# A change to a kernel

A Trainium2 kernel in Tile. Each change is traced through the code before it is run; then its result is given, and at the end why.

## The inputs

From the reference program:

~~~python
D_MODEL = 1024
BATCH = 1
SEQ = 128
DEPTH = 1
DEC_BATCH = 1
DEC_SEQ = 512
PAST_LEN = 256
GRID_W = 64
CHUNK = 128
N_RET_HEADS = 4
RET_DK = D_MODEL // 8
RET_DV = D_MODEL // 4
RET_QK = N_RET_HEADS * RET_DK
RET_V = N_RET_HEADS * RET_DV
N_SG_GROUPS = 4
SG_WIDTH = D_MODEL
SG_GROUP = SG_WIDTH // N_SG_GROUPS
D_FF = ((8 * D_MODEL // 3 + 127) // 128) * 128
N_MOD = 9
ROPE_THETA = 10000.0
EPS = 1e-6
IN_SIZES = (RET_QK, RET_QK, RET_V, RET_V, SG_WIDTH, SG_WIDTH, 2 * D_MODEL)
IN_WIDTH = sum(IN_SIZES)
IN_SPLITS = tuple(int(s) for s in np.cumsum(IN_SIZES)[:-1])
kernel_name = "hybrid_retention_gmlp_diffusion_step"
_first_inputs = setup_inputs
_narrow_inputs = setup_inputs
~~~

The reference program's inputs, by name, type and shape:

~~~text
x_prompt: float32 [1, 128, 1024]
x_sample: float32 [1, 512, 1024]
state_ret_fwd: float32 [1, 1, 4, 128, 256]
state_ret_bwd: float32 [1, 1, 4, 128, 256]
c: float32 [1, 1024]
c_ctx: float32 [1024]
w_ada: float32 [1, 1024, 9216]
b_ada: float32 [1, 9216]
g_norm: float32 [1, 6, 1024]
w_ffn1_in: float32 [1, 1024, 5632]
w_ffn1_out: float32 [1, 2816, 1024]
w_in: float32 [1, 1024, 7168]
ret_decay_logit: float32 [1, 2, 4]
g_ret: float32 [1, 1024]
w_ret_br: float32 [1, 1024, 1024]
g_sg: float32 [1, 1024]
b_sg: float32 [1, 1024]
w_sp: float32 [1, 4, 128, 128]
b_sp: float32 [1, 4, 128]
w_sg_br: float32 [1, 1024, 1024]
w_out: float32 [1, 1024, 1024]
w_ffn2_in: float32 [1, 1024, 5632]
w_ffn2_out: float32 [1, 2816, 1024]
~~~

## The kernel

This version passes the check below. Parts that the changes do not touch are left out, as marked.

~~~python
from collections import deque
from contextlib import ExitStack
import numpy as np
import concourse.bass as bass
import concourse.tile as tile
from concourse import mybir
from concourse._compat import with_exitstack
F32 = mybir.dt.float32
F32R = mybir.dt.float32r
I32 = mybir.dt.int32
BF16 = mybir.dt.bfloat16
AF = mybir.ActivationFunctionType
# ... lines 13 to 15 left out
KT = 8
T = 640
HT = T // 2
# ... lines 19 to 27 left out
NAHEAD = 5
# ... lines 29 to 31 left out
COLS = {"A": (0, NA), "B": (NA, T)}
GROUPS = {"A": ((0, NA, 0),), "B": ((NA, LAT, 0), (LAT, T, 1))}
@with_exitstack
def hybrid_kernel(ctx, tc, xT, wada, smalls, win1, wout1, wgrp, wmix, win2, wout2,
# ... lines 36 to 39 left out
    const = ctx.enter_context(tc.tile_pool(name="const", bufs=1))
    ring = ctx.enter_context(tc.tile_pool(name="ring", bufs=1))
    stat = ctx.enter_context(tc.tile_pool(name="stat", bufs=1))
    nrm = ctx.enter_context(tc.tile_pool(name="nrm", bufs=1))
    pm = ctx.enter_context(tc.tile_pool(name="pm", bufs=5, space=PSUM))
    px = ctx.enter_context(tc.tile_pool(name="px", bufs=3, space=PSUM))
    dram = ctx.enter_context(tc.tile_pool(name="dram", bufs=1, space=bass.MemoryType.DRAM))
    V, A, G, PE, SP = nc.vector, nc.scalar, nc.gpsimd, nc.tensor, nc.sync
# ... lines 48 to 50 left out
    def plain(ap, w, j, where=None):
        steps.append(("plain", len(src), w, j, where))
        last.append(len(steps) - 1)
        src.append((ap, w))
    def seven(apa, apb):
        for n in range(7):
            steps.append(("seven", len(src), n))
# ... lines 58 to 112 left out
                raw = ring.tile([P, KT * P], F32, tag="raw", name=f"raw{i}", bufs=RAW)
# ... lines 114 to 123 left out
    def ring_pair(name):
        owners.append([])
        return [ring.tile([P, KT * P], F32R, tag="w" + x, name=f"w{x}{name}", bufs=RING) for x in ("hi", "lo")]
    def half_slot(i, w):
# ... lines 128 to 132 left out
        owners[-1].append(i)
        return [x[:, o:o + w].rearrange("p (k j) -> p k j", j=P) for x in pair]
    S7 = {"add": (None, "V", "V", None, "V", None, "V"), "lo": ("V", "V", "V", "G", "V", "G", "V")}
    def do_add(i):
# ... lines 137 to 144 left out
        def add(dst, x, y):
            ENG[S7["add"][n]].tensor_tensor(dst, x, y, op=ALU.add)
# ... lines 147 to 149 left out
        elif n == 1:
            s = state["s1"] = add(state["sv"].tile([P, 512], F32, tag="s1", name=f"s1_{i}", bufs=1), a21, a22)
        elif n == 2:
            s = state["s2"] = add(state["sv"].tile([P, 512], F32, tag="s2", name=f"s2_{i}", bufs=1), state["s1"], a11)
# ... lines 154 to 159 left out
        else:
            s = add(a12, a12, state["s2"])
            del raws[r], raws[r + 1]
        parts_[i] = s.rearrange("p (k j) -> p k j", j=P)
    def do_hi(i):
# ... lines 165 to 167 left out
        else:
# ... lines 169 to 172 left out
            elif where is None:
                state["half"] = None
                hi, lo = map(view, ring_pair(i))
                owners[-1].append(i)
# ... lines 177 to 183 left out
    def do_lo(i, eng=None):
        kind, *_, n = steps[i]
        hi, lo = wts[i]
        eng = ENG[S7["lo"][n]] if kind == "seven" else eng or state["eng"] or (V if i % 2 else G)
# ... lines 188 to 222 left out
    def take(ahead=2, eng=None):
        i = state["use"]
        state["use"] += 1
        stream(i + 1 + ahead, eng)
        return wts.pop(i)
# ... lines 228 to 237 left out
    mods = const.tile([P, 2, 72], F32, name="mods")
# ... lines 239 to 248 left out
    F0 = stat.tile([P, KT, T], F32, name="F0")
    f1_cm = tc.tile_pool(name="pf1", bufs=1)
    F1 = f1_cm.__enter__().tile([P, KT, T], F32, name="F1")
# ... lines 252 to 258 left out
    HH = stat.tile([P, KT, T], F32R, name="HH")
    HL = stat.tile([P, KT, T], F32R, name="HL")
    xscr = dram.tile([P, KT, T], F32, name="xscr")
    gscr = dram.tile([2, KT, P, T], F32, name="gscr")
# ... lines 263 to 267 left out
        V.tensor_scalar(v, src, scale, EPS, op0=ALU.mult, op1=ALU.add)
# ... lines 269 to 274 left out
    def mm3(ps, w, h, ks, c0, c1, kk0=0, start=None, stop=None):
# ... lines 276 to 290 left out
    class Norm:
# ... lines 292 to 306 left out
        def add(self, sq, eng):
            if eng is PE:
                self.terms.append(sq)
            else:
                eng.tensor_tensor(self.acc, self.acc, sq, op=ALU.add)
        def colsum(self, cs=None):
# ... lines 313 to 315 left out
            self.R = cs
# ... lines 317 to 320 left out
        def rsqrt(self):
            nb = self.n // P
            self.rs = self.pool.tile([P, 4], F32, tag="rs", name=f"rs{self.tag}", bufs=2)[:, :nb]
            newton_rsqrt(self.pool, self.rs, self.R[:, 0:nb * P].rearrange("p (b j) -> p b j", j=P)[:, :, 0], 1.0 / 1024, self.tag)
        def spread(self):
            for b in range(self.n // P):
                PE.matmul(self.R[:, b * P:(b + 1) * P], lhsT=self.rs[:, b:b + 1].to_broadcast([P, P]), rhs=ident, start=True, stop=True)
    def ntmp(pool, n, name):
        return pool.tile([P, NA], F32, tag="ntmp", name=name, bufs=5)[:, :n]
    def h_pre(pool, part, R, X, k, si, mi, tag, act=False):
        c0, c1 = COLS[part]
        t = ntmp(pool, c1 - c0, f"ht{tag}{part}{k}")
        hf = ntmp(pool, c1 - c0, f"hf{tag}{part}{k}")
        V.tensor_tensor(t, X[:, k, c0:c1], R[:, :c1 - c0], op=ALU.mult)
        for g0, g1, g in GROUPS[part]:
            s, m = sv[:, g, si, k:k + 1], mods[:, g, mi * KT + k:mi * KT + k + 1]
            A.activation(HH[:, k, g0:g1], t[:, g0 - c0:g1 - c0], AF.Identity, bias=m, scale=s)
            if act:
                A.activation(hf[:, g0 - c0:g1 - c0], t[:, g0 - c0:g1 - c0], AF.Identity, bias=m, scale=s)
            else:
                V.tensor_scalar(hf[:, g0 - c0:g1 - c0], t[:, g0 - c0:g1 - c0], s, m, op0=ALU.mult, op1=ALU.add)
        return hf
    def h_post(part, hf, k, eng):
        c0, c1 = COLS[part]
        eng.tensor_tensor(HL[:, k, c0:c1], hf, r32(HH[:, k, c0:c1]), op=ALU.subtract)
    def x_tile(pool, part, R, X, Y, k, si, tag):
        c0, c1 = COLS[part]
        t = ntmp(pool, c1 - c0, f"xt{tag}{part}{k}")
        V.tensor_tensor(t, Y[:, k, c0:c1], R[:, :c1 - c0], op=ALU.mult)
        for g0, g1, g in GROUPS[part]:
            V.scalar_tensor_tensor(X[:, k, g0:g1], t[:, g0 - c0:g1 - c0], sv[:, g, si, k:k + 1], X[:, k, g0:g1],
                                   op0=ALU.mult, op1=ALU.add)
        return t
    adas = {"dma": 0, "use": 0}
    def ada_load(upto):
        while adas["dma"] < min(upto, 72):
            d = adas["dma"]
# ... lines 358 to 361 left out
            SP.dma_start(wa, wada[ADA[d]])
            adas[d] = wa
            adas["dma"] += 1
    def ada_lat(t):
        jk = pa.tile([P, 1024], BF16, tag="junk", name=f"junk{t}", bufs=1)
        V.tensor_tensor_reduce(out=jk, in0=adas[t], in1=cb[:, 0, :], scale=1.0, scalar=0.0,
                               op0=ALU.mult, op1=ALU.add, accum_out=mods[:, 0, ADA[t]:ADA[t] + 1])
    def ada_ctx(t):
        jk = pa.tile([P, 1024], BF16, tag="junk", name=f"junkc{t}", bufs=1)
        V.tensor_tensor_reduce(out=jk, in0=adas[t], in1=cb[:, 1, :], scale=1.0, scalar=0.0,
                               op0=ALU.mult, op1=ALU.add, accum_out=mods[:, 1, ADA[t]:ADA[t] + 1])
    def ada_step(n):
        for _ in range(n):
            t = adas["use"]
# ... lines 376 to 379 left out
            ada_ctx(t)
            adas["use"] += 1
            if t % 8 == 7:
                mod_done(ADA[t] // 8)
    ADA = [c * 8 + k for k in range(8) for c in (1, 0)] + list(range(16, 72))
    NORM_OF = {1: 0, 2: 1, 4: 2, 5: 3, 7: 4, 8: 5}
    def mod_first(k, g):
        m = mods[:, g, 0:16].rearrange("p (c k) -> p c k", c=2)[:, :, k]
        V.tensor_tensor(m, m, bada_s[:, 0:16].rearrange("p (c k) -> p c k", c=2)[:, :, k], op=ALU.add)
        V.scalar_tensor_tensor(sv[:, g, 0, k:k + 1], mods[:, g, 8 + k:9 + k], 1.0, gn[:, 0, k:k + 1], op0=ALU.add, op1=ALU.mult)
    def mod_done(c):
        V.tensor_tensor(mods[:, :, c * 8:c * 8 + 8], mods[:, :, c * 8:c * 8 + 8],
                        bada_s[:, c * 8:c * 8 + 8].unsqueeze(1).to_broadcast([P, 2, 8]), op=ALU.add)
        if c in NORM_OF:
            i = NORM_OF[c]
            gb = gn[:, i, :].unsqueeze(1).to_broadcast([P, 2, KT])
            src = mods[:, :, c * 8:c * 8 + 8]
# ... lines 397 to 400 left out
    class Boundary:
        def __init__(self, X, Y, SRC, kt, accumulate, si, sn, mn, tag, spill=None, out=None, pre=()):
            self.X, self.Y, self.SRC, self.kt, self.accumulate = X, Y, SRC, kt, accumulate
# ... lines 404 to 432 left out
        def op_e(self, p, m):
            c0, c1 = COLS[p]
            y, ps = self.Y[:, m, c0:c1], self.t.pop(("m" + p, m))
# ... lines 436 to 439 left out
        def op_q(self, p, m):
            c0, c1 = COLS[p]
            self.t["q" + p, m] = self.n1[p].square(self.Y[:, m, c0:c1])
# ... lines 443 to 452 left out
        def op_x(self, p, k):
            self.t["x" + p, k] = x_tile(nrm, p, self.n1[p].R, self.X, self.Y, k, self.si, self.tag)
# ... lines 455 to 459 left out
        def op_o(self, p, k=None, single=False):
# ... lines 461 to 463 left out
            else:
                k0 = k if single else k - 1
                SP.dma_start(self.out[:, k0:k + 1, c0:c1], self.X[:, k0:k + 1, c0:c1])
# ... lines 467 to 475 left out
        def op_h(self, p, k, eng):
            self.t["h" + p, k] = h_pre(nrm, p, self.n2[p].R, self.X, k, self.sn, self.mn, self.tag, eng is A)
        def op_l(self, p, k, eng):
            h_post(p, self.t.pop(("h" + p, k)), k, eng)
        def op_z(self, p, k):
            for g0, g1, g in GROUPS[p]:
                y = self.Y[:, k, g0:g1]
                A.activation(y, y, AF.Copy, scale=sv[:, g, self.si, k:k + 1])
        def op_r(self, p):
            c0, c1 = COLS[p]
            r = self.t["r" + p] = self.n1[p].acc
            A.copy(r, self.n1[p].R[:, :c1 - c0])
        def op_g(self, p, k, eng):
            c0, c1 = COLS[p]
            y = self.Y[:, k, c0:c1]
            eng.tensor_tensor(y, y, self.n1[p].R[:, :c1 - c0] if eng is V else self.t["r" + p], op=ALU.mult)
        def op_f(self, p, k, eng):
            x = self.X[:, k, slice(*COLS[p])]
            eng.tensor_tensor(x, x, self.Y[:, k, slice(*COLS[p])], op=ALU.add)
    ENG = {"V": V, "G": G, "A": A, "P": PE, "s": True}
    H = (HH, HL)
    nb = T - NA
    def psum(name):
        return pm.tile([P, 512], F32, tag="pm", name=name)
    def ffn(opener, Y, tag, lead, bgs, parts, defer=False):
# ... lines 501 to 507 left out
        def blockB(f, j, w, later=False, free=False):
            psB = (px if free else pm).tile([P, 512], F32, tag="px" if free else "pm", name=f"pB{tag}{f}")
            def one():
                mm3(psB[:, 0:nb], w[0], H, range(KT), NA, T)
            def two():
                mm3(psB[:, nb:2 * nb], w[1], H, range(KT), NA, T)
                evac(f, j, "B", psB[:, :nb], psB[:, nb:2 * nb])
# ... lines 515 to 519 left out
        for p, (f0, f1) in enumerate(parts):
# ... lines 521 to 531 left out
            while f < f1:
                pair = []
                for ab in "ab":
                    if lead:
                        pair.append(lead.pop(0))
                    else:
                        w, ps = take(), psum(f"p{ab}{tag}{f}")
                        mm3(ps[:, :NA], w, H, range(KT), 0, NA)
                        pair.append((w, ps))
# ... lines 541 to 549 left out
            if p < len(parts) - 1:
                for m in range(KT):
                    w = take()
                    for part in "AB":
# ... lines 554 to 556 left out
                        if p == 0:
                            A.copy(Y[:, m, c0:c1], ps[:, :c1 - c0])
                        else:
                            V.tensor_tensor(Y[:, m, c0:c1], Y[:, m, c0:c1], ps[:, :c1 - c0], op=ALU.add)
                    bgs(1)
        return f1 - f0, HID, deferred
    def right_forms(pool, h, TH, TL, tag):
# ... lines 564 to 567 left out
        def make(k):
# ... lines 569 to 574 left out
            def form(n, f, to, x, y, eng):
                def go():
# ... lines 577 to 584 left out
                    late.append(lambda: V.tensor_tensor(tl[n][:, k, :], t[to], r32(th[n][:, k, :]), op=ALU.subtract))
# ... lines 586 to 591 left out
        todo.append(lambda: late.popleft()())
        right = [(lambda k, n=n: (th[n][:, k, :], tl[n][:, k, :])) for n in range(4)]
        at = lambda kk, c: lambda k: (hh[:, kk + k, c * HT:(c + 1) * HT], hl[:, kk + k, c * HT:(c + 1) * HT])
        return [at(0, 0), right[0], right[1], at(q, 0), right[2], right[3], at(q, 1)], todo
    def pair7(name, forms, out):
        X, Yb, Z = {}, {}, {}
# ... lines 598 to 616 left out
        def q0():
            prod(0, X, "X", True)
            keep("p1")
        def q1():
            prod(1, Z, "Z", True)
        def q2():
            prod(2, X, "X", False)
            keep("u2")
        def q3():
            prod(3, Yb, "Y", True)
            out.c11(plus("p1", Yb[0]))
        def q4():
            prod(4, X, "X", False)
            keep("u3")
            out.c22(plus("u3", Z[0]))
        def q5():
            prod(5, X, "X", False)
            out.c21(X[0])
        def q6():
            prod(6, Z, "Z", False)
            out.c12(plus("u2", Z[0]))
        return q0, q1, q2, q3, q4, q5, q6
    def ffn7(HID, Y, tag, lead, open_forms, tasks, parts):
# ... lines 640 to 642 left out
        at = state["use"] - NE
# ... lines 644 to 658 left out
        def out_part(p, n):
# ... lines 660 to 665 left out
            def done(m, part, ps):
                y = Y[:, m, slice(*COLS[part])]
# ... lines 668 to 670 left out
                    V.tensor_tensor(y, y, ps, op=ALU.add)
                run_tasks(2)
            early = []
            def start(m):
                w = take7(at + m)
                early.extend((w, m, part, mul(w, m, part, range(n - 1))) for part in "AB")
            at = state["use"]
            state["use"] += KT
            start(0)
            yield
            start(1)
            for w, m, part, ps in early:
                done(m, part, mul(w, m, part, range(n - 1, n), ps))
            for m in range(2, KT):
                w = take7(at + m)
                for part in "AB":
                    done(m, part, mul(w, m, part, range(n)))
        f0, f1 = parts[0]
        pairs = list(zip(ws, pss))
        finish(lambda i: evac(i, "A", pss[2 * i][:, :NA], pss[2 * i + 1][:, :NA]))
        forms = close = None
        for j in range(f1 - f0):
            if j >= 2:
                while len(pairs) < 2 * j + 2:
                    i = state["use"]
                    state["use"] += 1
                    flow(i)
                    w, ps = wts[i], psum(f"p{tag}{j}{len(pairs) % 2}")
                    mm3(ps[:, :NA], w, H, range(KT), 0, NA)
                    pairs.append((w, ps))
                evac(j, "A", pairs[2 * j][1][:, :NA], pairs[2 * j + 1][1][:, :NA])
            psB = (px if j == 0 else pm).tile([P, 512], F32, tag="px" if j == 0 else "pm", name=f"pB{tag}{j}")
            for i in range(2):
                mm3(psB[:, i * nb:(i + 1) * nb], pairs[2 * j + i][0], H, range(KT), NA, T)
                run_tasks(2)
            evac(j, "B", psB[:, :nb], psB[:, nb:2 * nb])
            for i in range(2):
                del wts[at + 2 * j + i]
            if j < 3:
                flow(state["use"] - 1)
            if 2 * j + 2 == NE:
                forms, close = open_forms()
        for _ in out_part(0, f1 - f0):
            pass
        run_tasks(len(tasks))
        class Gated:
            def __init__(self, j):
                self.j = j
            def c11(self, s):
                A.activation(s, s, AF.Silu)
                self.s = s
            def c21(self, ps):
                V.scalar_tensor_tensor(self.s, ps, -1.0, self.s, op0=ALU.mult, op1=ALU.mult)
                put(self.j, 0, HT, self.s)
            def c22(self, s):
                self.b = s
            def c12(self, s):
                A.activation(s, s, AF.Silu)
                V.scalar_tensor_tensor(self.b, self.b, -1.0, s, op0=ALU.mult, op1=ALU.mult)
                put(self.j, HT, T, self.b)
        for p, (f0, f1) in enumerate(parts):
            if p == 0:
                continue
            held = ()
            for f in range(f0, f1):
                q = pair7(f"{tag}{f}", forms, Gated(f - f0))
                q[0]()
                for g in held:
                    g()
                for g in q[1:5]:
                    g()
                held = q[5:]
            out = out_part(p, f1 - f0) if p < len(parts) - 1 else iter(())
            next(out, None)
            for g in held:
                g()
            for _ in out:
                pass
        close()
        return f1 - f0
# ... lines 751 to 761 stand in the diff
        qA6 uA2V eA4 uA6G mA7 eA7 qA4 uA4G uA3G uA1G qA7 d0 uA7V cA nA G d1 sA xA2 xA3 xA0 xA5 G wB1 pA0 pA3 mB0
        yA3G mB1 mB4 eB1 xA1 pA5 pA1 pA2 xA4 eB0 xA6 xA7 pA6 qB0 pA4 yA5G yA2G yA1G eB4 yA6G pA7 yA7P wB3 wB5
        yA4P mB3 mB5 mB2 eB3 eB5 eB2 G qB4 qB3 qB2 qB1 qB5 uB3V uB5G uB2G uB4G CA NA mB6 eB6 V G qB6 uB6V SA
        hA0A mB7 uB1V eB7 lA0G qB7 uB7P hA1V lA1G hA2A lA2G cB nB k0:1 k0:2 k1:1 k1:2 sB k0:0 k2:2 k2:1 k1:0
        hA4A hA3A xB0"""
    B1B = """
        xB1 pB0 hA5A xB2 pB1 pB2 lA4G lA3G k2:0 k3:2 lA5G yB2G yB1G xB4 xB5 xB3 k4:2 K0:0 k3:1 K1:0 k4:1 k5:2
        k3:0 k5:1 k4:0 pB5 pB4 pB3 xB6 pB6 hA7A xB7 pB7 hA6V k5:0 yB7P yB5G yB3G yB4G yB6G lA7V lA6V CB k6:1
        k7:1 k6:2 NB E1 SB k6:0 k7:0 K0:1 hB0V hB1V hB2V k7:2 K0:2 lB0V E0 E2 lB1V lB2G hB3V hB4V lB3V lB4V hB6V
        hB5V lB5G lB6V hB7A lB7V K1:2 K1:1 k0:3 k1:3 k0:4 k1:4 k2:4 k2:3 k3:3 k3:4 k4:4 k4:3 k5:3 k6:3 k5:4 k7:3
        k6:4 k7:4 oA oB V V E3 E4"""
    B2A = """
        V G V wA0 mA0 mA1 mA2 wA3 G eA1 mA3 wA4 eA0 G eA3 qA0 qA3 qA1 mA5 mA6 mA4 eA2 G eA6 eA5 eA4 qA4 qA2 mA7
        qA6 qA5 eA7 uA1V uA2V uA5V wB0 qA7 uA6V uA4V uA3V uA7V cA mB0 nA wB1 sA mB1 eB0 G xA0 xA2 G xA1 xA7 xA4
        xA3 wB5 pA0 eB1 pA2 pA1 yA1G yA2G mB5 mB3 xA6 xA5 pA4 qB0 eB5 mB2 pA7 eB3 pA3 qB1 eB2 pA6 qB2 pA5 yA4G
        uB1G mB4 yA6P yA3V yA7V yA5V V G G qB3 CA uB2V NA uB3V mB6 SA eB6 eB4 qB4 hA0V qB5 hA1V lA0V uB4G mB7
        uB5G lA1G qB6 G eB7 hA2V qB7 hA4A k0:0 uB6V lA2V uB7V k0:1 k0:2 k0:3 k1:3 k0:4 cB hA3A k1:2 k1:0 k1:4
        hA5A nB sB k2:2 lA5V xB2 xB0 xB4 lA3G lA4G xB3 pB0 k3:2 k2:3 k2:0 pB4 pB2 hA6A xB1 pB3 pB1 yB4G k3:3
        k1:1 k2:4 k4:2 k0:5 k2:1 yB1P k3:1 k3:4 yB2G yB3G lA6G xB6 xB7 xB5 k5:2 k3:0 k4:0 k4:4 k4:3 k1:5 k5:3
        pB7 pB6 pB5 yB6V yB5V hA7V yB7G lA7G k6:2 k2:5 CB k6:3 k5:4 k4:1 NB k7:2 SB k5:0 k7:3 k6:4 k5:1 k3:5
        k4:5 k6:1 k6:0 k7:1 k7:0 k5:5 k6:5 k7:5 k7:4"""
    B2B = """
        hB1V hB7V hB0A hB2V hB3V hB4A lB2V lB3V lB0V hB5V lB7G lB1G hB6V lB6V lB4G E1 E0 lB5G"""
    B3 = """
        G V G V G G G V jA jB wA1 wA0 wA3 mA1 eA1 mA0 eA0 qA0 mA3 mA2 mA5 mA4 eA2 eA4 eA5 mA6 eA3 mA7 qA5 qA3 qA1 qA4 zA3 zA4 zA0 uA3V
        eA6 eA7 uA1G uA4G qA6 qA2 uA2G uA5V uA6V zA2 zA6 qA7 uA7V mB0 mB1 cA mB3 mB4 nA eB0 eB3 eB1 sA rA zA7
        qB0 zA1 qB1 mB2 mB5 mB6 eB4 gA4V fA4V gA3V fA3G gA2G fA2G gA6V fA6G uB1V gA7V fA7G gA0G fA0G eB2 eB5 qB3
        zA5 zB1 qB2 zB0 qB5 qB4 zB3 gA5V fA5V uB4V gA1G fA1G oA7 oA1 oA5 oA3 eB6 uB5V uB3V uB2V mB7 qB6 zB5 zB4
        eB7 uB6V qB7 uB7P cB zB7 zB6 zB2 nB sB rB gB4G gB0V gB1V fB0V oB0s fB4G oB4s gB3V gB2V fB1G oB1s fB2V
        oB2s gB7V fB3G oB3s gB5V fB7G gB6V fB5V oB5s oB7s fB6V oB6s"""
    def decays(pool, dst):
        e = pool.tile([P, 8], F32, name="lg_e")
        z = pool.tile([P, 8], F32, name="lg_z")
        z2 = pool.tile([P, 8], F32, name="lg_z2")
        acc = pool.tile([P, 8], F32, name="lg_acc")
        lg = pool.tile([P, 8], F32, name="lg")
        V.tensor_scalar(e, lgm, -1.0, None, op0=ALU.mult)
        V.tensor_tensor(e, e, lgm, op=ALU.min)
        A.activation(e, e, AF.Exp)
        yield
        V.tensor_scalar(z, e, 2.0, None, op0=ALU.add)
        V.reciprocal(z, z)
        V.tensor_tensor(z, z, e, op=ALU.mult)
        V.tensor_tensor(z2, z, z, op=ALU.mult)
        V.memset(acc, 1.0 / 19)
        for n in (17, 15, 13, 11, 9, 7, 5, 3, 1):
            V.tensor_tensor(acc, acc, z2, op=ALU.mult)
            V.tensor_scalar(acc, acc, 1.0 / n, None, op0=ALU.add)
            if n in (15, 9):
                yield
        V.tensor_tensor(acc, acc, z, op=ALU.mult)
        V.tensor_scalar(lg, lgm, 0.0, None, op0=ALU.min)
        V.scalar_tensor_tensor(lg, acc, -2.0, lg, op0=ALU.mult, op1=ALU.add)
        for h in range(NH):
            lf, lb = lg[:, h:h + 1], lg[:, NH + h:NH + h + 1]
            V.tensor_scalar(Dm[:, h, :], dst[:, 0, :], lf, None, op0=ALU.mult)
            V.scalar_tensor_tensor(Dm[:, h, :], dst[:, 1, :], lb, Dm[:, h, :], op0=ALU.mult, op1=ALU.add)
        yield
        A.activation(gC, lg, AF.Exp, scale=float(P))
        for h in range(NH):
            lf, lb = lg[:, h:h + 1], lg[:, NH + h:NH + h + 1]
            A.activation(Dm[:, h, :], Dm[:, h, :], AF.Exp)
            A.activation(Gfb[:, h, 0, :], dst[:, 2, :], AF.Exp, scale=lf)
            A.activation(Gfb[:, h, 1, :], dst[:, 3, :], AF.Exp, scale=lb)
            A.activation(kdv[:, h, 0:1], dv[:, 0:1], AF.Exp, scale=lf)
            A.activation(kdv[:, h, 1:2], dv[:, 1:2], AF.Exp, scale=lb)
        yield
        QS = float(P) ** -0.5
        for h in range(NH):
            V.tensor_tensor(Dm[:, h, :], Dm[:, h, :], ident, op=ALU.add)
            V.tensor_scalar(Dm[:, h, :], Dm[:, h, :], QS, None, op0=ALU.mult)
        V.tensor_scalar(Gfb, Gfb, QS, None, op0=ALU.mult)
    with ExitStack() as es:
        ada_cm = tc.tile_pool(name="ada", bufs=1, side="right")
        pa = ada_cm.__enter__()
        st_cm = tc.tile_pool(name="start", bufs=1)
        st = st_cm.__enter__()
        cb = pa.tile([P, 2, 1024], F32, name="cb")
        dst = pa.tile([P, 4, P], F32, name="dst")
        sums = st.tile([P, 1024], F32, name="sums")
        st_tiles = [st.tile([P, 1024], F32, name=f"st{i}") for i in range(NWA - WA - 2)]
        SP.dma_start(small, smalls)
        SP.dma_start(F0[:, 0:4, 0:NA], xT[:, 0:4, 0:NA])
        SP.dma_start(F0[:, 4:8, 0:NA], xT[:, 4:8, 0:NA])
        A.dma_start(cst, consts[:, 0:P + 4])
        nxA, nxB = (Norm(nrm, p, "x0" + p) for p in "AB")
        acc2 = ntmp(nrm, NA, "acc2")
        pes = [px.tile([P, 512], F32, tag="px", name=f"adaps{i}") for i in range(2)]
        hfs, ws1, ps1, cps = {}, [], [], []
        def pe_out(k):
            return pes[PEP.index(k) % 2][:, 0:192].rearrange("p (c g r) -> p c g r", c=2, g=2)
        def o_c(i):
            cps.append(psum(f"c{i}"))
            for j in range(4):
                c = cT[:, i // 2, i % 2 * 4 + j:i % 2 * 4 + j + 1]
                PE.matmul(cps[i][:, j * P:(j + 1) * P], lhsT=c.to_broadcast([P, P]), rhs=ident, start=True, stop=True)
        def o_s(i):
            A.activation(cb[:, i // 2, i % 2 * 512:i % 2 * 512 + 512], cps[i], AF.Copy)
        def o_q(k):
            x = F0[:, k, 0:NA]
            acc = (nxA.acc, acc2)[k % 2]
            if k < 2:
                A.activation(acc, x, AF.Square)
            else:
                sq = ntmp(nrm, NA, f"sqx0{k}")
                A.activation(sq, x, AF.Square)
                V.tensor_tensor(acc, acc, sq, op=ALU.add)
            if k == KT - 1:
                V.tensor_tensor(nxA.acc, nxA.acc, acc2, op=ALU.add)
        def o_d(x):
            if x == "x":
                SP.dma_start(F0[:, :, NA:T], xT[:, :, NA:T])
            elif x[0] == "w":
                load(int(x[1:]))
            else:
                ada_load(int(x))
        def o_T(t, n="48"):
            n = int(n)
            w = adas[t].rearrange("p (k j) -> p k j", k=KT)
            for kk in range(KT):
                PE.matmul(pe_out(t // 2)[:, t % 2, :, :n], lhsT=w[:, kk, :], rhs=cT[:, :, kk].unsqueeze(2).to_broadcast([P, 2, n]),
                          start=kk == 0, stop=kk == KT - 1)
        def o_m(k):
            if k not in PEP:
                return mod_first(k, 0)
            m = mods[:, :, 0:16].rearrange("p g (c k) -> p c g k", c=2)[:, :, :, k]
            b = bada_s[:, 0:16].rearrange("p (c k) -> p c k", c=2)[:, :, k]
# ... lines 889 to 896 stand in the diff
            hfs[KT + k] = h_pre(nrm, "B", nxB.R, F0, k, 0, 0, "f0", act)
        def o_N(n):
            a, b = sums, F1_tiles[2]
            if n < 2:
                A.activation((a, b)[n].rearrange("p (k t) -> p k t", k=4), F0[:, 4 * n:4 * n + 4, NA:T], AF.Square)
            else:
                V.tensor_tensor(a, a, b, op=ALU.add)
                V.tensor_tensor(a[:, :512], a[:, :512], a[:, 512:], op=ALU.add)
                V.tensor_tensor(nxB.acc, a[:, :256], a[:, 256:512], op=ALU.add)
        def o_k(k, us="01234"):
            for i in map(int, us):
                if len(ps1) == i:
# ... lines 909 to 924 stand in the diff
            "Y": lambda: (nxB.colsum(pes[1][:, 256:512]), nxB.rsqrt()), "Z": nxB.spread,
        }
        def run(script):
            for op in script.split():
                arg = op[1:].split(":")
                OPS[op[0]](*([] if not arg[0] else [arg[0] if op[0] == "d" else int(arg[0])]), *arg[1:])
        def finish(evac):
            evac(0)
            evac(1)
            run(START2)
            SP.dma_start(dst.rearrange("p n j -> p (n j)"), consts[:, P + 4:5 * P + 4])
            adas["use"] = 16
            state["cap"] = len(src)
        run(START1)
        cnt = {"n": 0}
        def bgs(kind):
            cnt["n"] += 1
            if cnt["n"] == 1:
                cnt["dec"] = decays(pa, dst)
            next(cnt["dec"], None)
            if kind == 0:
                ada_step(2)
            elif cnt["n"] % 4:
                ada_step(1)
        def open_hidden():
            st_cm.__exit__(None, None, None)
            p = es.enter_context(tc.tile_pool(name="ffn1", bufs=1, reuse_waits="tile"))
            return p, (p.tile([P, 6, T], F32R, name="hidh1"), p.tile([P, 6, T], F32R, name="hidl1"))
        kt, HID, deferred = ffn(open_hidden, F1, "f1", (ws1, ps1, finish), bgs, PARTS1, True)
        ada_step(72)
        ada_cm.__exit__(None, None, None)
        state["wx"] = es.enter_context(tc.tile_pool(name="wx1", bufs=1, side="right", reuse_waits="tile"))
        state["nwx"] = 2
        b1 = Boundary(F0, F1, HID, kt, True, 1, 2, 3, "n1", spill=xscr, pre=deferred)
        g0 = range(state["use"], state["use"] + 5)
        state["use"] += 5
        pg0, pg1 = {}, {}
        def o_k0(k, *cs):
            for c in cs:
                if c not in pg0:
                    pg0[c] = psum(f"pg0{c}")
                tok_mm(pg0[c], wts[g0[k // 2]], k, c)
        def o_k1(k, *cs):
            for c in cs:
                if c not in pg1:
                    pg1[c] = psum(f"pg1{c}")
                tok_mm(pg1[c], wts[g0[4]], k, c)
        b1.lead = {"k": o_k0, "K": o_k1}
        b1.run(B1A)
    bg = deque()
    def bgrun(n=1):
        for _ in range(n):
            if bg:
                bg.popleft()()
    mix_cm = tc.tile_pool(name="mix1", bufs=1, reuse_waits="tile")
    ph = mix_cm.__enter__()
    rp = ph.tile([P, 2, 4, 64], F32, name="rp")
    SP.dma_start(rp, rope)
    def head_evac(h):
        vs = {}
        def go(c, ps):
            if not vs:
                vs["qk"] = ph.tile([P, NCK, 256], F32, tag="qk", name=f"qk{h}", bufs=1)
            A.copy(vs["qk"][:, c, :], ps[:, :256])
            vh, vl = vs[c] = [ph.tile([P, 256], F32R, tag="v" + x, name=f"v{x}{h}{c}", bufs=8) for x in "hl"]
            A.copy(vh, ps[:, 256:])
            if h == 0:
                t = ntmp(nrm, 256, f"v{c}")
                A.copy(t, ps[:, 256:])
                G.tensor_tensor(vl, t, r32(vh), op=ALU.subtract)
            else:
                V.tensor_tensor(vl, ps[:, 256:], r32(vh), op=ALU.subtract)
        return vs, go
    def mm3v(ps, w, v, stop):
        for n, (a, b) in enumerate(((0, 0), (0, 1), (1, 0))):
            PE.matmul(ps, lhsT=w[a], rhs=v[b], start=n == 0, stop=stop and n == 2)
    def head_tasks(h, v):
        t = {}
        qkv = v["qk"]
        def s_rope():
# ... lines 1005 to 1018 left out
        def s_kd():
            hi, lo = t["kd"] = [ph.tile([P, NCK, 2, P], F32R, tag=f"kd{i}", name=f"kd{h}{i}", bufs=1) for i in range(2)]
            for d in range(2):
                A.activation(hi[:, :, d, :], qkv[:, :, 128:256], AF.Copy, scale=kdv[:, h, d:d + 1])
# ... lines 1023 to 1037 left out
        def s_sc(cs):
            def go():
# ... lines 1040 to 1050 left out
                G.tensor_tensor(lo, s, r32(hi), op=ALU.subtract)
            return go
        def s_st(pairs):
            def go():
                if "S" not in t:
                    t["S"] = ph.tile([P, 2, 3, 256], F32, tag="S", name=f"S{h}", bufs=1)
                S = t["S"]
# ... lines 1058 to 1060 left out
                for n, (d, c) in enumerate(pairs):
# ... lines 1062 to 1069 left out
                    prev = t["st"][:, d, :] if c == edge else S[:, d, c - 1 + d, :]
                    V.scalar_tensor_tensor(S[:, d, to - 1 + d, :], prev, gC[:, d * NH + h:d * NH + h + 1], pn, op0=ALU.mult, op1=ALU.add)
            return go
        def s_pv(cs):
            def go():
# ... lines 1075 to 1077 left out
                for n, c in enumerate(cs):
                    o = ps[:, n * 256:(n + 1) * 256]
                    mm3v(o, [x[:, c, :] for x in t["sT"]], v[c], c == 4)
                    if c < 4:
                        sf = t["st"][:, 0, :] if c == 0 else t["S"][:, 0, c - 1, :]
                        sb = t["st"][:, 1, :] if c == 3 else t["S"][:, 1, c, :]
# ... lines 1084 to 1112 left out
    ahead = {1: (wts[g0[4]], pg1)}
    rate = {"n": 1}
    def group(g, evac):
# ... lines 1116 to 1119 left out
        for u in range(4):
            w = w0 if u == 0 and w0 else take7() if g == 5 else take(eng=V)
# ... lines 1122 to 1128 left out
    for h in range(NH):
        vs, move = head_evac(h)
        if h == 0:
            b1.lead["E"] = lambda c: move(c, pg0[c])
            b1.run(B1B)
# ... lines 1134 to 1147 left out
    def close_heads():
# ... lines 1149 to 1152 left out
        tail["R"] = [pool.tile([P, KT * T], F32R, name=x) for x in ("R2", "R3")]
        tail["cm"] = tc.tile_pool(name="ft1", bufs=1, side="right", reuse_waits="tile")
        tail["forms"], todo = right_forms(tail["cm"].__enter__(), H, *tail["R"], "h")
# ... lines 1156 to 1160 left out
    bg.append(close_heads)
    group(5, vs_evac(1))
    def one(w, src, name, mid=None):
# ... lines 1164 to 1167 left out
        psB = pm.tile([P, 512], F32, tag="pm", name=name + "B")
        mm3(psB[:, :nb], w, src, range(KT), NA, T)
# ... lines 1170 to 1187 left out
    for m in range(KT - 4, KT):
        g1 = one(take7(), H, f"gr{m}", lambda: bgrun(4))
        for i, part in enumerate("AB"):
            c0, c1 = COLS[part]
            s = ntmp(nrm, c1 - c0, f"tg{m}{part}")
            A.activation(s, g1[i], AF.Sigmoid)
            stores.append((gscr[1, m, :, c0:c1], s))
# ... lines 1195 to 1201 left out
    forms, (R2, R3) = tail["forms"], tail["R"]
    Z = tuple(x.rearrange("p (k t) -> p k t", k=KT) for x in (R2, R3))
    held = []
# ... lines 1205 to 1216 left out
    halves = (slice(0, HT), slice(HT, T))
# ... lines 1218 to 1239 left out
    class Stored(Gate):
# ... lines 1241 to 1243 left out
        def then(self, m, h, d):
            bg.append(lambda: SP.dma_start(gscr[self.i, m, :, h], d))
    with tc.tile_pool(name="mix2", bufs=1, side="right", reuse_waits="tile") as ph:
# ... lines 1247 to 1255 left out
        class Gelu(Gate):
# ... lines 1257 to 1259 left out
            def dst(self, n, h, s):
                if n not in self.gu:
                    self.gu[n] = ph.tile([P, T], F32, tag="gu", name=f"gu{self.m + n}", bufs=2)
# ... lines 1263 to 1268 left out
        def sp_step(m, s):
# ... lines 1270 to 1272 left out
            for part, cs in (("A", (0, 1, 2)), ("B", (3, 4))):
# ... lines 1274 to 1282 left out
        bg.append(row_sums)
# ... lines 1284 to 1286 left out
    with tc.tile_pool(name="mix3", bufs=1, side="right", reuse_waits="tile") as ph:
        sevens([("gr0", Stored(0, 1))])
        gates = {}
        def tmp640(name):
            return ph.tile([P, T], F32, tag="t640", name=name, bufs=5)
# ... lines 1292 to 1308 left out
        for n in range(1, 7):
            last7[n]()
            bgrun()
            for m in {1: (0, 1), 2: (2, 3), 4: (4, 5), 5: (6, 7)}.get(n, ()):
                split(Z, m, VS[:, :, m * P:(m + 1) * P], G if m in (1, 3) else V)
        bgrun(len(bg))
        for m in range(KT):
            s1 = one(take7(), Z, f"sg{m}")
            for i, part in enumerate("AB"):
                c0, c1 = COLS[part]
                V.tensor_tensor(F1[:, m, c0:c1], gates[0, m][:, c0:c1], s1[i], op=ALU.mult)
            split(H, m, chunks(F0[:, m, :]))
# ... lines 1321 to 1323 left out
        for m in range(KT):
            r1 = one(take7(), H, f"rt{m}")
# ... lines 1326 to 1330 left out
            split(Z, m, chunks(s))
            reload(1, m + 2)
        state["hfree"] = True
    with ExitStack() as es:
# ... lines 1335 to 1337 left out
        SP.dma_start(F1[:, :, NA:T], xscr[:, :, NA:T])
        b2 = Boundary(F1, F0, Z, KT, False, 3, 4, 6, "n3", spill=xscr)
        first, ps2 = state["use"], []
        state["use"] += NAHEAD + 1
        def o_k2(k, *us):
            for i in us:
                if len(ps2) == i:
                    ps2.append(psum(f"pAf2_{i}") if i < NAHEAD else px.tile([P, 512], F32, tag="px", name=f"pAf2_{i}"))
                mm3(ps2[i][:, :NA], wts[first + i], H, [k], 0, NA, kk0=k, start=k == 0, stop=k == KT - 1)
        b2.lead = {"k": o_k2}
        b2.run(B2A)
        HID = tuple(R2[:, i * 4 * T:(i + 1) * 4 * T].rearrange("p (k t) -> p k t", k=4) for i in range(2))
        state["stop"] = len(steps)
        tasks = deque()
        def finish2(evac):
            b2.lead["E"] = evac
            b2.run(B2B)
            b2.run("oA oB")
            f1_cm.__exit__(None, None, None)
        def open_forms():
# ... lines 1358 to 1360 left out
            forms, todo = right_forms(fm, H, fm.tile([P, KT * T], F32R, name="TH2"), R3, "f")
# ... lines 1362 to 1365 left out
        X2 = fx.tile([P, KT, T], F32, name="X2")
        b3 = Boundary(X2, F0, HID, kt, True, 5, None, None, "n5", spill=xscr, out=yT)
        b3.run(B3)
def _layout(inp):
    def feat(a):
        return np.ascontiguousarray(a.reshape(-1, P).T)
# ... lines 1372 to 1376 left out
    d["xT"] = x.T.reshape(KT, P, T).transpose(1, 0, 2)
    direct = np.isin(np.arange(72), [c * 8 + k for k in PEP for c in (0, 1)])[:, None, None]
    d["wada"] = np.where(direct, mtile(inp["w_ada"][0]), inp["w_ada"][0].T.reshape(72, P, 1024))
    d["smalls"] = np.concatenate([
        inp["g_norm"][0].reshape(48, P).T, feat(inp["b_ada"][0]), feat(inp["g_ret"][0]),
# ... lines 1382 to 1415 left out
_OUTS = [(P, KT, T), (NH, P, 256), (NH, P, 256)]
def kernel(**inputs):
# ... lines 1418 to 1422 left out
    for name in _INS:
        a = host[name]
        arrays[f"in_{name}_dram"] = a
        args.append(nc.dram_tensor(f"in_{name}_dram", a.shape, mybir.dt.from_np(a.dtype), kind="ExternalInput").ap())
    for i, shape in enumerate(_OUTS):
        args.append(nc.dram_tensor(f"out_{i}_dram", shape, F32, kind="ExternalOutput").ap())
# ... lines 1429 to 1432 left out
    y = np.ascontiguousarray(yT.transpose(1, 0, 2).reshape(1024, T).T)
    return (np.ascontiguousarray(y[LAT:])[None], np.ascontiguousarray(y[:LAT])[None],
            nsf[None, None], nsb[None, None])
~~~

## The check

Each version is built for the chip and then run in the instruction-level simulator with its race detector on. The run must end, and the outputs must be finite and agree with the reference within bounds. A version can fail by a data race, a semaphore race, a deadlock, NaN or inf, wrong values, a read of memory that it has not written, or a refusal by the build. The simulator fills memory that was never written with NaN and refuses most reads of bytes that still belong to an earlier tile. Tile gives a tile its slot at its first write; tiles of one tag take their slots in the order in which the code first writes them, while other ready work may be reordered; a deadlock over slots is found when the kernel is built.

## Change 1, to the kernel above

~~~diff
--- before.py
+++ after.py
@@ -751,11 +751,10 @@
     WA = 2
     NWA = 12
     START1 = """
-        d2 i dw2 d4 c0 c1 c2 q0 dw5 q1 q2 q3 c3 q4 q5 q6 d12 s1 T0:4 T1:48 d10 q7 A dx s0 T2 R G V T3:32 m0 h0
-        m1 d3 s3 g0 H1 k0:0 V k0:1 dw1 g1 G k1:0 s2 T4:48 k0:2 V L6 L7 k1:1 m3 k1:2 h3 T5:8 k0:3 m2 k0:4 M7
-        T8:48 H2 T9:24 l2 M6 k1:3 m4 h4 N1 g3 d16 L10 L11 N0 l4 m5 H5 k1:4 L12 M10 k2 N2 S6 L13 k3 k4 m6 M11
-        T14:16 M12 S10 S7 S11 h6 M13 Y S13 T15:48 m7 Z h7 g5 b0 n5 b1 b2 S12 g6 n3 B0 b3 B1 g7 b4 B4 a5 B2 n6 C3
-        k5 b6 k6 b7 C6 k7 C7 B5"""
+        d2 i dw2 d4 c0 c1 c2 q0 dw5 q1 q2 q3 c3 q4 q5 q6 d12 s1 T0:4 T1:48 d10 q7 A dx s0 T2 R G V T3:32 m0 h0 m1 d3
+        s3 g0 H1 k0:0 V k0:1 dw1 g1 G k1:0 s2 T4:48 k0:2 V L6 L7 k1:1 m3 k1:2 h3 T5:8 k0:3 m2 k0:4 T8:48 H2 T9:24
+        l2 k1:3 m4 h4 N1 g3 d16 L10 L11 N0 l4 m5 H5 k1:4 L12 k2 L13 g5 k3 k4 m6 T14:16 h6 N2 T15:48 m7 Y g6 h7 Z g7
+        b0 a1 B0 X6 X7 n3 B1 b2 k5 k6 a3 B2 X10 X11 n5 B3 b4 k7 a5 B4 X12 X13 n6 B5 a6 b7 C6 C7"""
     START2 = ""
     B1A = """
         V wA0 G mA0 G V eA0 wA2 qA0 V mA3 mA5 wA6 mA6 wA1 mA1 mA2 mA4 eA3 eA5 G eA6 qA5 uA5V eA2 eA1 qA3 qA2 qA1
@@ -889,8 +888,6 @@
             for c in range(2):
                 V.tensor_tensor(m[:, 1 - c], pe_out(k)[:, c, :, 0], b[:, 1 - c:2 - c].to_broadcast([P, 2]), op=ALU.add)
             V.scalar_tensor_tensor(sv[:, :, 0, k], m[:, 1], 1.0, gn[:, 0, k:k + 1].to_broadcast([P, 2]), op0=ALU.add, op1=ALU.mult)
-        def o_S(t):
-            A.activation(adas[t], adas[t], AF.Copy, accum_out=mods[:, 1, ADA[t]:ADA[t] + 1])
         def o_h(k, act=True):
             hfs[k] = h_pre(nrm, "A", nxA.R, F0, k, 0, 0, "f0", act)
         def o_b(k, act=False):
@@ -909,16 +906,16 @@
                     ps1.append(psum(f"pAf1_{i}"))
                 mm3(ps1[i][:, :NA], ws1[i], H, [k], 0, NA, kk0=k, start=k == 0, stop=k == KT - 1)
         OPS = {
-            "c": o_c, "s": o_s, "q": o_q, "d": lambda *xs: [o_d(x) for x in xs], "T": o_T, "m": o_m, "S": o_S, "h": o_h, "H": lambda k: o_h(k, False), "b": o_b, "a": lambda k: o_b(k, True), "N": o_N, "k": o_k,
+            "c": o_c, "s": o_s, "q": o_q, "d": lambda *xs: [o_d(x) for x in xs], "T": o_T, "m": o_m, "h": o_h, "H": lambda k: o_h(k, False), "b": o_b, "a": lambda k: o_b(k, True), "N": o_N, "k": o_k,
             "i": lambda: A.activation(cT, cT, AF.Silu),
             "V": lambda: ws1.append(take(0, V)),
-            "G": lambda: ws1.append(take(0, G)),
+            "G": lambda: ws1.append(take(0, V)),
             "L": ada_lat,
-            "M": lambda t: G.tensor_tensor(adas[t], adas[t], cb[:, 1, :], op=ALU.mult),
+            "M": ada_ctx,
             "X": ada_ctx,
             "l": lambda k: h_post("A", hfs[k], k, V),
-            "g": lambda k: h_post("A", hfs[k], k, G),
-            "B": lambda k: h_post("B", hfs[KT + k], k, G),
+            "g": lambda k: h_post("A", hfs[k], k, V),
+            "B": lambda k: h_post("B", hfs[KT + k], k, V),
             "C": lambda k: h_post("B", hfs[KT + k], k, V),
             "n": lambda k: mod_first(k, 1),
             "A": lambda: (nxA.colsum(), nxA.rsqrt()), "R": nxA.spread,
~~~

### Trace

1. Hunks in order.
- Hunk 1 rewrites START1. It removes M7 M6 M10 M11 M12 M13, S6 S10 S7 S11 S13 S12 and adds X6 X7 X10 X11 X12 X13. The b, a, n, B, C, g, k, N, Y, Z tokens are reordered. It touches `mods[:, 1]`, `sv[:, 1, 0]`, `HH`, `HL`, tags `ntmp` (5 slots) and `junk` (1 slot), `ps1`, `pes[1]`.
- Hunk 2 deletes `o_S`, the ScalarE accumulate into `mods[:, 1, ADA[t]]`.
- Hunk 3 drops key "S", maps "M" to `ada_ctx`, and moves "G", "g" and "B" from GpSimd to V.

2. Does the script call a missing key? The new START1 holds no capital S and no M token. The lower-case `s0..s3` map to `o_s`, which stays. `X6` parses to `ada_ctx(6)`. Every token resolves.

3. Are the context modulations written before they are read? `ADA` for t < 16 is `c*8+k` with c in (1, 0): t=6 gives 11, t=7 gives 3, t=10 gives 13, t=11 gives 5, t=12 gives 14, t=13 gives 6. `mod_first(k, 1)` reads `mods[:, 1, k]` and `mods[:, 1, 8+k]`.
- n3 needs columns 3 and 11; X6 X7 stand directly before it.
- n5 needs 5 and 13; X10 X11 precede it.
- n6 needs 6 and 14; X12 X13 precede it.
- T tokens cover t = 0..5, 8, 9, 14, 15, that is k = 0, 1, 2, 4, 7, and `o_m` writes both g for those k. The definition of `PEP` is left out.
`ada_ctx` reads `adas[t]` and `cb[:, 1, :]`; s2 and s3 write `cb[:, 1]` earlier and d16 loads every `adas[t]` up to 15. The old M multiplied `adas[t]` in place; X leaves it intact, so L12 and L13 still read raw weights. The `junk` tile has no reader, so each one is released after its own write and the single slot passes along V.

4. Coverage of part A. `h_pre` tokens: h0 H1 h3 H2 h4 H5 h6 h7, all eight. `h_post` tokens: g0 g1 l2 g3 l4 g5 g6 g7, all eight. Against the matmuls: g0 precedes k0:0, g1 precedes k1:0, l2 precedes k2, g3 and g5 precede k3, l4 precedes k4, g6 and g7 precede k5 k6 k7. The k tokens run 0 to 7 for each bank, with `start=k == 0` first and `stop` at k7. m6 follows L12 and L13, and h6 follows m6; h7 follows m7. Part A is complete.

5. Coverage of part B. `o_b` is the only writer here of `HH[:, k, NA:T]` and of `hfs[KT + k]`. The old script had b0 b1 b2 b3 b4 a5 b6 b7. The new tail, token by token: `b0 a1 B0 X6 X7 n3 B1 b2 k5 k6 a3 B2 X10 X11 n5 B3 b4 k7 a5 B4 X12 X13 n6 B5 a6 b7 C6 C7`. The `h_pre` calls are b0, a1, b2, a3, b4, a5, a6, b7: k = 0..7, all present. The `h_post` calls are B0 B1 B2 B3 B4 B5 C6 C7, each after its own `h_pre`. n3 precedes a3, n5 precedes a5, n6 precedes a6; without that order `sv[:, 1, 0, k]` would be unwritten. `HH` and `HL` are fully written for columns NA:T before `blockB` reads them.

6. The norm for part B. N1 and N0 write the squares, N2 adds them and writes `nxB.acc`, Y runs `colsum(pes[1][:, 256:512])` and `rsqrt`, Z spreads, b0 reads `nxB.R`. The new order is N1 N0 ... N2 T15 m7 Y g6 h7 Z g7 b0, which keeps that chain. Formerly Y stood between T14 and T15; now it follows T15 and m7, so the accumulation group of T15 in columns 0:192 is closed before the matmuls of Y and Z. The Trainium skill, "PSUM — Partial Sum Buffer", states that a first matmul clears written-bits and not data, so finished sums are unharmed in any case. No group is left open across a `start=True` in `pes[1]`.

7. Can the five `ntmp` slots deadlock? Each `h_pre` takes t then hf; t ends with the last activation or `tensor_scalar`, hf ends at `h_post`. `acc2` ends at q7, before the first `h_pre`. Live hf tiles along the script:
- h0, g0, H1, g1: at most one hf plus one t.
- h3 (hf3 held), H2 (hf2, freed at l2), h4 (hf3, hf4, t: 3 slots), g3, l4.
- H5 until g5; h6 until g6; h7 until g7; one hf each time.
- b0, a1 (hf8, t, hf9: 3 slots), B0, B1; b2, a3 (3 slots), B2, B3; b4, a5, B4, B5.
- a6, b7 (3 slots), C6, C7.
The peak is 3 of 5 among these, and every holder is released by an instruction earlier in the script than the request that might need its slot. Whether `nxA.acc`, `nxB.acc` or `Norm.colsum` draw on this tag is in lines left out; the diff keeps their lifetime from N2 to Y as short as T15 m7. The old tail held hf8, hf9, hf10 and a t together at b2, so the new peak is lower. No cycle forms.

8. Engine moves. `h_post` is `tensor_tensor(HL[...], hf, r32(HH[...]), op=ALU.subtract)` with three SBUF operands starting at partition 0, the same instruction that "l" and "C" already issue on V. Both inputs start in quadrant 0, so the two-quadrant hang described in the Trainium skill, "VectorE: DVE Perf Modes", has no trigger. `take(0, V)` for "G" hands V to `do_lo`, the path that "V" uses three times; the count of takes stays at five (G V V G V) for `ws1[0..4]`, and k0:0 to k0:4 each follow the take they index. The body of `do_lo` is left out.

9. Removed blocks and neighbours. The removed M on GpSimd and S on ScalarE carried waits on `adas[t]` and `cb`; Tile derives the waits of X afresh from its operands. X7 writes `mods` through `accum_out` and n3 reads it as the next V instruction. The Trainium skill, "VectorE: DVE Perf Modes", warns that such a same-engine read needs a semaphore; the access goes through the tile `mods` outside any critical section, so Tile tracks the read after write. The pair `L13 ... m6` has the same form. The slots of `adas[6..13]` are released by X instead of S, all inside START1, before `st_cm.__exit__` in `open_hidden` and before later `ada_load` calls in program order.

10. Numerics and space. The fused multiply and accumulate on V in fp32 replaces a GpSimd product and a ScalarE sum of the same 1024 terms; only rounding order differs. The bf16 `junk` output is discarded, and `ada_step` uses this same `ada_ctx` for t ≥ 16. No tile or tag is added.

11. Weighing. Steps 2 to 10 each closed: keys resolve, all sixteen `h_pre` and `h_post` pairs exist, slot pressure falls, PSUM groups are not interleaved. The riskiest new access is the read of `mods[:, 1, k]` and `mods[:, 1, 8+k]` in `mod_first(k, 1)`, closed by `accum_out=mods[:, 1, ADA[t]:ADA[t] + 1]` in `ada_ctx` with X6 X7, X10 X11, X12 X13 ahead of n3, n5, n6. The residual risk is a slot deadlock through unprinted lines. The version is expected to pass.

Verdict before the run: it passes the check (chance of passing: 88 in 100).

### Result

The version passed the check.

## Why change 1 passed

A near version deadlocked:

~~~text
DeadlockException: Deadlock detected!
Tile raw8_775 (needed by I-776, InstDMACopy from kernel.py::114) is waiting for a slot of tag 'raw' of pool 'ring' (bufs=3); all of that tag's slots are held by raw5_711, raw6_713, raw7_715.
Tile hff0B2_540 (needed by I-543, InstTensorScalarPtr from kernel.py::341) is waiting for a slot of tag 'ntmp' of pool 'nrm' (bufs=5); all of that tag's slots are held by hff0A6_480, hff0A7_518, hff0B0_524, hff0B1_533, htf0B2_539.
If the tiles on a line above must be live at the same time, raise bufs= for their tag or give some of them another tag.
  line 1426, in kernel: with tile.TileContext(nc) as tc:
~~~

From that version to this one:

~~~diff
--- before.py
+++ after.py
@@ -753,7 +753,7 @@
     START1 = """
         d2 i dw2 d4 c0 c1 c2 q0 dw5 q1 q2 q3 c3 q4 q5 q6 d12 s1 T0:4 T1:48 d10 q7 A dx s0 T2 R G V T3:32 m0 h0 m1 d3
-        s3 g0 H1 k0:0 V k0:1 dw1 g1 G k1:0 s2 T4:48 k0:2 V L6 L7 k1:1 m3 k1:2 h3 T5:8 k0:3 m2 k0:4 M7 T8:48 H2 T9:24
-        l2 M6 k1:3 m4 h4 N1 g3 d16 L10 L11 N0 l4 m5 H5 k1:4 L12 M10 k2 N2 L13 k3 k4 m6 M11 T14:16 M12 h6 M13 Y
-        T15:48 m7 Z h7 g5 b0 n5 b1 b2 g6 n3 B0 b3 B1 g7 b4 B4 a5 B2 n6 C3 k5 b6 k6 b7 C6 k7 C7 B5"""
+        s3 g0 H1 k0:0 V k0:1 dw1 g1 G k1:0 s2 T4:48 k0:2 V L6 L7 k1:1 m3 k1:2 h3 T5:8 k0:3 m2 k0:4 T8:48 H2 T9:24
+        l2 k1:3 m4 h4 N1 g3 d16 L10 L11 N0 l4 m5 H5 k1:4 L12 k2 L13 g5 k3 k4 m6 T14:16 h6 N2 T15:48 m7 Y g6 h7 Z g7
+        b0 a1 B0 X6 X7 n3 B1 b2 k5 k6 a3 B2 X10 X11 n5 B3 b4 k7 a5 B4 X12 X13 n6 B5 a6 b7 C6 C7"""
     START2 = ""
     B1A = """
~~~

The tight place is tag `ntmp` (`bufs=5`). Each `h_pre` takes `t` and `hf`, and `hf` is held until its `h_post`. The check's rule and the message decide the case: a tile gets its slot at its first write and waits while all slots are held.

The near version kept the old tail, `h6 ... h7 g5 b0 n5 b1 b2 g6`. At `b2` it needs hf of A6, A7, B0 and B1, then t and hf of B2: six tiles for five slots. The message lists exactly these: `hff0A6_480`, `hff0A7_518`, `hff0B0_524`, `hff0B1_533`, `htf0B2_539`, with `hff0B2_540` waiting at I-543, the VectorE `tensor_scalar`.

The original kernel has the same order, but `g` and `B` ran on GpSimd, so `g6` could free a slot while VectorE waited. With them on V, the releasing instructions likely stood behind I-543; the message does not name them, nor why they were not reordered ahead. The `raw` wait is likely a consequence; its lines are left out.

This version releases first: `g6 h7 Z g7 b0 a1 B0`, then `B1 b2`, `B3 b4`, `B5 a6`. At most two `hf` and one `t` are live, 3 of 5, so no request waits on a later instruction. Behaviour on a chip: not run.

The trace in hindsight. Step 7 decided it: peak 3 of 5, each release ahead of the request that would need its slot. False steps:

- Step 7, "held hf8, hf9, hf10 and a t together at b2": hf6 and hf7 were also held, six tiles.
- Step 9, "`adas[6..13]` are released by X": X covers 6, 7, 10, 11, 12, 13; T8 and T9 read 8 and 9.
- Step 10, "No tile or tag is added": six `junkc` tiles are added under the existing tag `junk`.

Step 8 did not link the move to V with slot release. Steps 3 and 6 rested on the unprinted `PEP`, step 7 on the left-out parts of `Norm`, step 8 on those of `do_lo`. Step 8 says that the body of `do_lo` is left out, but its first lines, with the choice of `eng`, are printed. The pass settles step 11's doubt about a slot deadlock at build.

To carry over. When a change moves the last reader of a tagged tile onto the engine that first writes later tiles of that tag, count the live tiles in code order, the request included, against `bufs`. An order that exceeded `bufs` and passed with the reader on another engine can deadlock at build.
